# A change to a kernel

A Trainium2 kernel in raw Bass. Each change is traced through the code before it is run; then its result is given, and at the end why.

## The inputs

From the reference program:

~~~python
D_MODEL = 1024
BATCH = 1
SEQ = 256
DEPTH = 1
EPS = 1e-6
GRID_W = 64
D_MIX = D_MODEL
GLA_HEADS = 4
GLA_DK = 64
GLA_DV = 128
GLA_KEY_WIDTH = GLA_HEADS * GLA_DK
GLA_WIDTH = GLA_HEADS * GLA_DV
GLA_GATE_RANK = 16
GLA_GATE_NORM = 16.0
GLA_CHUNK = 64
ATT_HEADS = 8
ATT_KV_HEADS = 2
ATT_HEAD_DIM = 64
ATT_WIDTH = ATT_HEADS * ATT_HEAD_DIM
ATT_KV_WIDTH = ATT_KV_HEADS * ATT_HEAD_DIM
Q_BLOCK = 128
ROPE_THETA = 10000.0
N_GROUPS = 8
EXPERTS_PER_GROUP = 8
N_EXPERTS = N_GROUPS * EXPERTS_PER_GROUP
TOP_K = 2
D_EXPERT = 512
MOE_BLOCK = 128
IN_SIZES = (GLA_KEY_WIDTH, GLA_KEY_WIDTH, GLA_WIDTH, GLA_WIDTH,
            GLA_GATE_RANK, GLA_GATE_RANK,
            ATT_WIDTH, ATT_KV_WIDTH, ATT_KV_WIDTH)
D_IN = 2336
N_MEM = 256
NORM_EPS = 1e-6
NEG_INF = -1e30
MIX_WIDTH = D_MODEL
MOBA_WIDTH = MIX_WIDTH // 2
RET_WIDTH = MIX_WIDTH - MOBA_WIDTH
MOBA_HEAD_DIM = 64
MOBA_HEADS = MOBA_WIDTH // MOBA_HEAD_DIM
MOBA_BLOCK = 256
MOBA_TOPK = 3
MOBA_Q_BLOCK = 32
def setup_inputs(seed=0):
    out = dict(first_inputs(seed))
    for name, value in second_inputs(seed + 1).items():
        if name != "x":
            out[name + "_2"] = value
    return out
def setup_inputs(seed=0):
    import zlib
    import numpy as np
    out = dict(_drawn_inputs(seed))
    spreads = {}
    factors = {'gla_up_fwd_bias': 2.936,
     'gla_out_gain': 3.78,
     'q_norm_gain': 2.859,
     'k_norm_gain': 2.768,
     'b_group': 4.863,
     'b_expert': 5.897,
     'att_out_gain': 4.025,
     'norm2_gain': 2.816}
    for name, (base, spread) in spreads.items():
        noise = np.random.default_rng([zlib.crc32(name.encode()), seed]).standard_normal(out[name].shape)
        drawn = base * np.exp(spread * noise) if base else spread * noise
        out[name] = __import__('jax').numpy.asarray(drawn.astype(out[name].dtype))
    for name, factor in factors.items():
        out[name] = (out[name] * factor).astype(out[name].dtype)
    return out
~~~

## The kernel

This version passes the check below. Parts that the changes do not touch are left out, as marked.

~~~python
from contextlib import ExitStack
import numpy as np
import concourse.bass as bass
from concourse import mybir
F32 = mybir.dt.float32
I32 = mybir.dt.int32
ALU = mybir.AluOpType
ACT = mybir.ActivationFunctionType
AX = mybir.AxisListType
P = 128
SEQ, D = 256, 1024
TT = SEQ // P
KD = D // P
EPS = 1e-6
GLA_H, GLA_DK, GLA_DV, GLA_CHUNK, GLA_RANK = 4, 64, 128, 64, 16
GATE_NORM = 16.0
GQA_H, GQA_KV, HD = 8, 2, 64
NG, EPG, NE, F_EXP = 8, 8, 64, 512
# ... lines 19 to 24 left out
POST_SLOTS = (2, 3, 4, 5, 0)
# ... lines 26 to 37 left out
RING, SLOT = 6, 4096
TOK = 32
BATCH = 4
NB = NE // BATCH
MAX_ROUNDS = SEQ // TOK
# ... lines 43 to 46 left out
PRE_UNITS = 8
FAR = 4096.0
GQA_PAIRS = [(0, 2), (1, 3), (4, 6), (5, 7)]
MOE_UNITS = [(part, q) for q in range(BATCH) for part in ("gate", "up", "down")]
assert len(MOE_UNITS) == 2 * RING
def shape_constants():
# ... lines 53 to 55 left out
    same = (s // GLA_CHUNK) == (t // GLA_CHUNK)
    half = GLA_CHUNK // 2
# ... lines 58 to 61 left out
    cols = {
# ... lines 63 to 68 left out
        "rounds": np.tile(TOK * np.arange(1, MAX_ROUNDS), (P, 1)),
# ... lines 70 to 83 left out
    at, n = {}, 0
    for name, a in cols.items():
        at[name] = (n, n + a.shape[1])
# ... lines 87 to 110 left out
def build(nc, t_in, consts, out):
    c1_at, c2_at = consts["c1_at"], consts["c2_at"]
    with ExitStack() as ctx:
# ... lines 114 to 116 left out
        for signal, stages in (
# ... lines 118 to 124 left out
            for group in stages.split():
                names = group.split("+")
                for i, stage in enumerate(names):
# ... lines 128 to 152 left out
        def S(name):
            name = counted.get(name, (name,))[0]
            if name not in sems:
                sems[name] = ctx.enter_context(nc.semaphore(name))
            return sems[name]
        def at(name, value):
            _, base, stride = counted.get(name, (name, 0, 1))
            return S(name), base + stride * value
# ... lines 161 to 167 left out
        big = sb("big", 6144)
# ... lines 169 to 175 left out
        stat = sb("stat", 128)
# ... lines 177 to 183 left out
        ident = C1("ident")
        bank = [ctx.enter_context(nc.psum_tensor(f"bank{i}", [P, 512], F32)) for i in range(8)]
# ... lines 186 to 190 left out
        proj = big[:, 0:TT * D_IN].rearrange("p (t c) -> p t c", t=TT)
# ... lines 192 to 205 left out
        small = big[:, TT * D_IN:6144]
# ... lines 207 to 219 left out
        negmax = stat[:, 64:80]
        esum = stat[:, 80:96]
        ersum = stat[:, 96:112]
        cut_at = [0]
        def cut(n):
            cut_at[0] += n
            return big[:, cut_at[0] - n:cut_at[0]]
        w_route = aux[:, 6144:6144 + KD * 72].rearrange("p (k e) -> p k e", k=KD)
        b_route = aux[:, 6720:6792]
        y_batch = cut(D)
        temps_at = [0]
        def temp(n):
            temps_at[0] += n
            return y_batch[:, temps_at[0] - n:temps_at[0]]
        logits = temp(2 * 72).rearrange("p (t e) -> p t e", t=TT)
        rt = [temp(128).rearrange("p (t e) -> p t e", t=TT) for _ in range(3)]
        r8 = [temp(16).rearrange("p (t e) -> p t e", t=TT) for _ in range(6)]
        rg = [temp(16).rearrange("p (t e) -> p t e", t=TT) for _ in range(4)]
        rs = [temp(TT) for _ in range(12)]
        picked = cut(2 * NE).rearrange("p (t e) -> p t e", t=TT)
        gate_of = cut(2 * NE).rearrange("p (t e) -> p t e", t=TT)
        place = cut(TT * (NE + BATCH)).rearrange("p (t e) -> p t e", t=TT)
# ... lines 242 to 252 stand in the diff
        proj2 = big[:, :].rearrange("p (t c) -> p t c", t=TT)
        xn_flat = xn[:, :, :].rearrange("p t d -> p (t d)")
        c_kT = aux[:, 4096:6144].rearrange("p (k s) -> p k s", k=KD)
        c_v = aux[:, 0:2048].rearrange("p (t d) -> p t d", t=TT)
        mem = row_gain
        cv_weights = [aux[:, k * D:(k + 1) * D] for k in range(4)] + [xT_[:, 0:D], xT_[:, D:2 * D], mix_[:, 0:D], mix_[:, D:2 * D]]
        CV_COLS = CK_COLS = D // NB
# ... lines 260 to 266 left out
        in2_scale = stat[:, 112:114]
# ... lines 268 to 285 left out
        c_qT = big[:, 0:2048].rearrange("p (k s) -> p k s", k=KD)
        ffT = big[:, 0:KF * SEQ].rearrange("p (k s) -> p k s", k=KF)
# ... lines 288 to 290 left out
        down_V, down_Q, down_R = row_gain[:, 1, 0:512], row_gain[:, 1, 512:1024], big[:, 5632:6144]
# ... lines 292 to 295 left out
        P4_PARTS = [(DOWN_BANK["P4"], slice(0, 256)), (bank[7], slice(256, 512))]
        LAST_PARTS = [slice(512, 1024), slice(0, 256), slice(256, 512)]
# ... lines 298 to 308 left out
        for u, c in enumerate(IN2_UNITS):
# ... lines 310 to 322 left out
        for n, kn in enumerate(DOWN_UNITS):
# ... lines 324 to 339 left out
        def down_parts(n):
# ... lines 341 to 343 left out
            rows = [down_S[n][:, P * h * i:P * h * (i + 1)].rearrange("p (k s) -> p k s", k=h) for i in range(4)]
            act_rows = [[ffT[:, 4 * n + h * j:4 * n + h * (j + 1), t * P:(t + 1) * P] for j in range(2)] for t in range(TT)]
            return w, sums, rows, act_rows
# ... lines 347 to 356 left out
        def _(sp):
            for t in range(TT):
                sp.dma_start(x[:, t, :], x_rows[:, t, :]).then_inc(S(f"x_in{t}"), 16)
            for g, (c, n) in enumerate(IN_UNITS):
                src = chunks(t_in["w_in"][0])[:, :, c:c + n]
                dst = slot(g)[:, 0:KD * n].rearrange("p (k c) -> p k c", k=KD)
                if g == 0:
                    sp.dma_start(dst[:, 0:4, :], src[:, 0:4, :]).then_inc(S("w1_first"), 16)
                    sp.dma_start(dst[:, 4:8, :], src[:, 4:8, :]).then_inc(S("w1_in0"), 16)
                else:
                    sp.dma_start(dst, src).then_inc(S(f"w1_in{g}"), 16)
# ... lines 368 to 372 left out
            def moe_load(u, expert):
                part, _ = MOE_UNITS[u]
                w = t_in["w_" + part][0, expert].rearrange("e (p k) c -> p (e k c)", p=P)
                sp.dma_start(slot(PRE_UNITS + u), w).then_inc(S(f"moe_in{u % RING}"), 16)
            def last_load(expert):
                w = t_in["w_down"][0, expert].rearrange("e (p k) c -> p (e k c)", p=P)
                dst, h = slot(PRE_UNITS + 2 * RING - 1), SLOT // 2
                sp.dma_start(dst[:, 0:h], w[:, 0:h]).then_inc(S(f"moe_in{RING - 1}"), 16)
                sp.dma_start(dst[:, h:], w[:, h:]).then_inc(S("moe_half"), 16)
            def moe_slot_free(u, done):
                part, q = MOE_UNITS[u - RING]
                n = done + q + 1 if u >= RING else done - BATCH + q + 1
                sp.wait_ge(*at({"gate": "moe_g", "up": "moe_gu", "down": "moe_d"}[part], n))
            def experts_of(b, u):
                return bass.ds(b * BATCH + MOE_UNITS[u][1], 1)
            rows = chunks(t_in["w_ckv_2"][0])
            def resident(dst, k, n, c, signal):
                sp.dma_start(dst.rearrange("p (k c) -> p k c", k=n), rows[:, k:k + n, c:c + D]).then_inc(S(signal), 16)
# ... lines 391 to 429 left out
            rounds = sp.value_load(rounds_i[0:1, 0:1], min_val=1, max_val=MAX_ROUNDS)
# ... lines 431 to 438 left out
            for u, (src, view, signal, value) in enumerate(post):
                if u < POST_RING:
                    part, q = MOE_UNITS[RING + (POST_SLOTS[u] - G2) % RING]
                    sp.wait_ge(S("moe_d" if part == "down" else "moe_gu"), rounds * NE + (q + 2 - BATCH))
                else:
                    sp.wait_ge(*at(post[u - POST_RING][2], post[u - POST_RING][3]))
                dst = view(post_slot(u))
                if isinstance(src, tuple):
                    for w in range(2):
                        sp.dma_start(dst[:, :, w, :], src[w]).then_inc(S(f"w2_in{u % POST_RING}"), 16)
                else:
                    h = src.shape[1] // 2
                    sp.dma_start(dst[:, 0:h, :], src[:, 0:h, :]).then_inc(S(f"w2_in{u % POST_RING}"), 16)
                    sp.dma_start(dst[:, h:, :], src[:, h:, :]).then_inc(S(f"w2_in{u % POST_RING}"), 16)
# ... lines 453 to 457 left out
        def _(pool):
            def load(dst, src, name):
                pool.dma_start(dst, src).then_inc(S(name), 16)
# ... lines 461 to 474 left out
            def rstd(name, n, width, col, ready):
                pool.wait_ge(*at(f"{name}_ss", ready))
                pool.tensor_scalar(stat[:, col:col + n], stat[:, col:col + n], 1.0 / width, EPS, ALU.mult,
                                   ALU.add).then_inc(S("pool_chain"), 1)
# ... lines 479 to 540 left out
            rstd_tile("of", 0, 56)
            pool.wait_ge(*at("last_ss", 2))
            pool.tensor_tensor(stat[:, 117:118], stat[:, 114:115], stat[:, 115:116], ALU.add).then_inc(S("pool_chain"), 1)
            pool.wait_ge(*at("pool_chain", pool_chain[0] + 1))
            pool.tensor_scalar(stat[:, 117:118], stat[:, 117:118], 1.0, EPS, ALU.mult, ALU.add).then_inc(S("pool_chain"), 1)
            pool.wait_ge(*at("pool_chain", pool_chain[0] + 2))
            pool.wait_ge(*at("last_ss", 3))
            pool.tensor_tensor(stat[:, 116:117], stat[:, 116:117], stat[:, 117:118], ALU.add).then_inc(S("pool_chain"), 1)
            pool.wait_ge(*at("pool_chain", pool_chain[0] + 3))
            pool.tensor_tensor(stat[:, 57:58], stat[:, 116:117], C1("neghalf", 0, 1), ALU.pow).then_inc(S("of_rstd"), 1)
        @block.tensor
        def _(pe):
# ... lines 553 to 596 left out
            def cross_attention(lag):
# ... lines 598 to 607 left out
                def turn(n):
# ... lines 609 to 655 left out
            for t in range(TT):
                pe.wait_ge(*at(f"x_in{t}", 16))
                transposes("n1", x, t, 4 + 2 * t)
                if t == 0:
                    pe.wait_ge(*at("firstgain_in", 16))
                    pe.transpose(bank[3][:, 0:KD], gain_rows[0:KD, :], ident[0:KD, 0:KD]).then_inc(S("colgain_tp"), 1)
# ... lines 662 to 668 left out
            pe.transpose(bank[7][:, 0:7 * KD], gain_rows, ident[0:7 * KD, 0:7 * KD]).then_inc(S("colgain_tp"), 1)
# ... lines 670 to 868 left out
            def gather(it, half):
                pe.wait_ge(*at("moe_sel", it + 1))
                for k in range(4 * half, 4 * half + 4):
                    for t in range(TT):
                        i = pe.matmul(bank[2 + half][:, (k % 4) * P:(k % 4 + 1) * P], xn[:, t, k * P:(k + 1) * P],
                                      sel[:, t, :], start=(t == 0), stop=(t == TT - 1))
                i.then_inc(S("moe_xg_mm"), 1)
            for half in range(2):
                gather(0, half)
            pe.wait_ge(*at("rounds_ready", 1))
            rounds = pe.value_load(rounds_i[0:1, 0:1], min_val=1, max_val=MAX_ROUNDS)
            with pe.Fori(0, rounds) as c, pe.Fori(0, NB) as b:
                it = c * NB + b
                def arrive(part, q):
                    u = MOE_UNITS.index((part, q))
                    pe.wait_ge(*at(f"moe_in{u % RING}", it * 32 + 16 * (u // RING + 1)))
                def hidden(part, q, dst, signal):
                    arrive(part, q)
                    w = slot(PRE_UNITS + MOE_UNITS.index((part, q))).rearrange("p (k c) -> p k c", k=KD)
                    for k in range(KD):
                        if (part, q, k) == ("gate", 0, 4):
                            pe.wait_ge(*at("moe_xg_v", it + 1))
                        for j in range(4):
                            i = pe.matmul(dst[TOK * j:TOK * (j + 1), 0:P], xg[:, k, TOK * q:TOK * (q + 1)],
                                          w[:, k, j * P:(j + 1) * P], start=(k == 0), stop=(k == KD - 1),
                                          tile_position=(0, TOK * j))
                    i.then_inc(S(signal), 1)
                def memory_rows(q):
                    t, keys = q % 2, q // 2
                    weights, n, c = (ck_weights, CK_COLS, P + t * CK_COLS) if keys else (cv_weights, CV_COLS, t * CV_COLS)
                    if q == 0:
                        pe.wait_ge(*at("cvw_in", 48))
                        pe.wait_ge(*at("moe_v_ev", it + 1))
# ... lines 902 to 906 left out
                def down(q):
                    arrive("down", q)
                    w = slot(PRE_UNITS + MOE_UNITS.index(("down", q))).rearrange("p (k c) -> p k c", k=4)
                    pe.wait_ge(*at("moe_hT", it * BATCH + q + 1))
                    if q >= 2:
                        pe.wait_ge(*at("moe_y_a", it * (2 * BATCH) + 2 * q - 2))
                        pe.wait_ge(*at("moe_y_v", it * (2 * BATCH) + 2 * q - 2))
                    for k in range(4):
                        if (q, k) == (BATCH - 1, 2):
                            pe.wait_ge(*at("moe_half", it * 16 + 16))
                        for m in range(4):
                            i = pe.matmul(bank[6 + q % 2][TOK * m:TOK * (m + 1), 0:SEQ],
# ... lines 919 to 956 stand in the diff
                post_wait(pe, g)
                linear(name, T, lhsT, u, unit_of(g))
            def out_linear(name, T, g, next_T):
                for t in range(TT):
                    wait_T(T, t)
                    for u in range(2):
                        if t == 0:
                            post_wait(pe, g + u)
# ... lines 965 to 971 stand in the diff
                    post_wait(pe, u)
                    w = unit_of(u)
                    for t in range(TT):
                        if u == 0:
                            wait_T("pm", t)
                        else:
# ... lines 978 to 989 left out
            pe.wait_ge(S("moe_v_ev"), rounds * NB + 1)
            for part, steps in enumerate((11, 11)):
                if part == 1:
                    pe.wait_ge(*at("ck_ev", 2))
                for half in range(2):
                    for j in range(2):
                        for t in range(TT):
                            i = pe.transpose(bank[6 + half][:, j * SEQ + t * P:j * SEQ + (t + 1) * P],
                                             moe_k[:, t, (4 * part + 2 * half + j) * P:(4 * part + 2 * half + j + 1) * P], ident)
# ... lines 999 to 1001 left out
            for w, c0 in enumerate((C_MQ, C_MK)):
                for r in range(4):
                    for t in range(TT):
                        i = pe.transpose(bank[2 + 2 * w + r // 2][:, (r % 2) * SEQ + t * P:(r % 2) * SEQ + (t + 1) * P],
                                         proj2[:, t, c0 + r * P:c0 + (r + 1) * P], ident)
# ... lines 1007 to 1022 left out
            def moba_turn(n):
# ... lines 1024 to 1026 left out
                for c in range(4):
                    i = pe.transpose(bank[4][:, c * P:(c + 1) * P], m_probs[:, n % 2, c * P:(c + 1) * P], ident)
# ... lines 1029 to 1046 left out
            def mix2_transposes(t):
                pe.wait_ge(*at("mix2_n", t + 1))
                for k in range(4):
                    i = pe.transpose(bank[4 + 2 * t + k // 2][:, (k % 2) * P:(k % 2 + 1) * P], mix[:, t, 512 + k * P:512 + (k + 1) * P], ident)
# ... lines 1051 to 1070 left out
            for n in range(8):
# ... lines 1072 to 1079 left out
                if n == 5:
                    pe.wait_ge(*at("rope", 2))
                    for w, c0 in enumerate((C_RQ, C_RK)):
                        for r in range(2):
                            for t in range(TT):
                                i = pe.transpose(bank[6 + w][:, r * SEQ + t * P:r * SEQ + (t + 1) * P],
                                                 proj2[:, t, c0 + r * P:c0 + (r + 1) * P], ident)
# ... lines 1087 to 1103 left out
            for t in range(TT):
                pe.wait_ge(*at(f"in2_ev{t}", 6))
                pe.wait_ge(*at("moba_o", t + 1))
                for u in range(2):
# ... lines 1108 to 1111 left out
                    product("out2", xT, u, t, unit_of(6 + u), third=(lambda: transposes("pc", xn, 0)) if (t, u) == (1, 1) else None,
                            rows=mix2_rows)
# ... lines 1114 to 1212 left out
            for part in range(2):
                down_product(4, "P4", part, part + 1)
                down_product(5, "P4", part, part + 1).then_inc(S("down_fin"), 1)
        @block.scalar
        def _(act):
# ... lines 1218 to 1227 left out
            def square(name, src, col, junk, t):
                A(junk[:, t, :], src[:, t, :], ACT.Square, accum_out=stat[:, col + t:col + t + 1]
                  ).then_inc(S(f"{name}_ss"), 1)
            def evac_T(name, gain=None, dst=xT, tiles=range(TT), b0=(4, 6)):
                for t in tiles:
                    act.wait_ge(*at(f"{name}_tp", t + 1))
                    src = bank[b0[t]]
                    if gain is None:
                        i = A(dst[:, 0:4, t * P:(t + 1) * P], src[:, :].rearrange("p (k s) -> p k s", k=4), ACT.Copy)
                    else:
                        for k in range(4):
                            i = A(dst[:, k, t * P:(t + 1) * P], src[:, k * P:(k + 1) * P], ACT.Copy,
# ... lines 1240 to 1244 left out
            for r, name in enumerate(("g_pre_mix_2", "g_mem_2", "g_pre_cross_2", "g_pre_ffn_2",
# ... lines 1246 to 1253 left out
            def in_evac(u):
                c, n = IN_UNITS[u]
                act.wait_ge(*at("in_mm", 2 * u + 1))
                A(proj[:, 0, c:c + n], bank[0][:, 0:n], ACT.Copy, scale=stat[:, 0:1]).then_inc(S("in_ev0"), 1)
# ... lines 1258 to 1287 left out
            A(gqT[:, :, :].rearrange("p r s -> p (r s)"), bank[5][:, :], ACT.Copy, scale=GLA_DK ** -0.5
              ).then_inc(S("gqkT"), 1)
            act.wait_ge(*at("gqa_tp", 1))
            for r in range(2):
                A(gqa_qT[:, 2 * r:2 * r + 2, :].rearrange("p r s -> p (r s)"), bank[2 + r][:, :], ACT.Copy,
                  scale=HD ** -0.5).then_inc(S("gqa_T"), 1)
            def gqa_exp(n):
# ... lines 1295 to 1297 left out
                for j, h in enumerate(GQA_PAIRS[n % 4]):
# ... lines 1299 to 1302 left out
            def gla_copies(t):
                act.wait_ge(*at("gla_o", t + 1))
                for odd in range(2):
                    src = bank[6 + odd][:, 0:2 * P].rearrange("p (r d) -> p r d", r=2)
                    for dst, f, name in ((o_gla[:, t, :], ACT.Copy, "gla_oc"), (gate_tmp[:, 1, t, :], ACT.Square, "gla_sq")):
                        A(dst.rearrange("p (r o d) -> p r o d", r=2, o=2)[:, :, odd, :], src, f).then_inc(S(name), 1)
# ... lines 1309 to 1329 left out
            for t in range(TT):
# ... lines 1331 to 1334 left out
                A(xn[:, t, :].rearrange("p (k q) -> p q k", k=KD), x[:, t, :].rearrange("p (q k) -> p q k", k=KD), ACT.Copy,
                  scale=stat[:, 4 + t:5 + t]).then_inc(S("n2_n"), 1)
# ... lines 1337 to 1341 left out
            def gathered(it):
                act.wait_ge(*at("moe_xg_mm", it * 2 + 1))
                for k in range(4):
                    i = A(xg[:, k, :], bank[2][:, k * P:(k + 1) * P], ACT.Copy, scale=moe_gain[:, k:k + 1])
                i.then_inc(S("moe_xg_a"), 1)
            gathered(0)
            act.wait_ge(*at("rounds_ready", 1))
            rounds = act.value_load(rounds_i[0:1, 0:1], min_val=1, max_val=MAX_ROUNDS)
# ... lines 1350 to 1356 stand in the diff
                    homes = [(home, kept.rearrange("p (t c) -> p t c", t=TT)) for home, kept in homes]
                    if q == 2:
                        act.wait_ge(*at("cvw_in", 48))
                        act.wait_ge(*at("ckw_in", 96))
                        for home, kept in homes:
                            A(kept, home, ACT.Copy)
                    act.wait_ge(*at("moe_g", it * BATCH + q + 1))
                    A(eg[:, q % 2, :], bank[q % 2][:, 0:P], ACT.Silu).then_inc(S("moe_e"), 1)
                    if q == BATCH - 1:
# ... lines 1366 to 1372 stand in the diff
                        for home, kept in homes:
# ... lines 1374 to 1380 stand in the diff
                for u in range(n):
                    act.wait_ge(*at(f"{name}_mm", 2 * u + 1))
                    A(dst_of(u), bank_of(u), ACT.Copy, scale=scale).then_inc(S(f"{name}_ev0"), 1)
            def two_chunks(dst, j):
                return dst[:, 2 * j:2 * j + 2, :].rearrange("p k s -> p (k s)")
            squares("pm", x, 38, mix, lambda t: act.wait_ge(*at("x_final", t + 1)))
            def in2_evac(u):
# ... lines 1388 to 1390 left out
                A(proj2[:, 0, IN2_UNITS[u]:IN2_UNITS[u] + 512], bank[0][:, :], ACT.Copy, scale=in2_scale[:, 0:1]).then_inc(S("in2_ev0"), 1)
            def moba_exp(n):
# ... lines 1393 to 1395 left out
                for j, h in enumerate(heads):
# ... lines 1397 to 1401 left out
            for n in range(4):
                act.wait_ge(*at("k_tp", 1 + n // 2))
                A(c_kT[:, 2 * n:2 * n + 2, :].rearrange("p k s -> p (k s)"), bank[6 + n % 2][:, :], ACT.Copy
                  ).then_inc(S("ck_ev"), 1)
            in2_evac(1)
            for r in range(2):
                act.wait_ge(*at("m_tp", r + 1))
                A(two_chunks(m_qT, r), bank[2 + r][:, :], ACT.Copy, scale=HD ** -0.5).then_inc(S("m_T"), 1)
# ... lines 1410 to 1417 left out
            A(two_chunks(r_qT, 0), bank[6][:, :], ACT.Copy).then_inc(S("r_T"), 1)
            in2_evac(5)
            for t in range(TT):
                act.wait_ge(*at("ret_o", t + 1))
                A(r_square[:, t, :], bank[6 + t][:, :], ACT.Square).then_inc(S("ret_sq"), 1)
                A(ret_o[:, t, :], bank[6 + t][:, :], ACT.Copy).then_inc(S("ret_oc"), 1)
# ... lines 1424 to 1427 left out
            for t in range(TT):
                gate(t)
                act.wait_ge(*at("mix2_tp", t + 1))
                A(xT[:, 4:6, t * P:(t + 1) * P], bank[4 + 2 * t][:, 0:2 * P].rearrange("p (k s) -> p k s", k=2), ACT.Copy
                  ).then_inc(S("mix2_Ta"), 1)
            def y_half(name, t):
                for u in range(2):
                    act.wait_ge(*at(f"{name}_mm", 2 * u + t + 1 if name == "down" else 2 * t + u + 1))
                    A(y[:, t, 512 * u:512 * (u + 1)], bank_y(name, u, t)[:, :], ACT.Copy).then_inc(S(f"{name}_ev{t}"), 1)
# ... lines 1437 to 1450 left out
            def cross_evac(t):
                act.wait_ge(*at("cross_pv", CROSS_H * t + 2))
                A(xT[:, 0:4, t * P:(t + 1) * P], cross_bank(t, 0)[:, :].rearrange("p (k s) -> p k s", k=4), ACT.Copy
# ... lines 1454 to 1471 left out
            def gate_up_turned(i):
                j = 2 * (GU_FIRST + i)
                act.wait_ge(*at("gs_tp", i + 1))
                A(ffT[:, j:j + 2, :].rearrange("p k s -> p (k s)"), bank[7][:, :], ACT.Copy).then_inc(S("ff_h"), 2)
            act.wait_ge(*at("ff_h", 4))
            for i in range(GU_SEVEN):
# ... lines 1478 to 1481 left out
                A(p1, gate_up_bank(i, 0), ACT.Copy).then_inc(S("gs_act"), 1)
# ... lines 1483 to 1487 left out
                A(p7, gate_up_bank(i, 2), ACT.Copy).then_inc(S("gs_act"), 1)
# ... lines 1489 to 1491 left out
                A(p5, gate_up_bank(i, 3), ACT.Copy).then_inc(S("gs_act"), 1)
# ... lines 1493 to 1495 left out
            A(down_p1, DOWN_BANK["P1"][:, :], ACT.Copy).then_inc(S("down_p1"), 1)
            y_square("down", "of", 56, 0)
            for n, c in enumerate(LAST_PARTS):
                act.wait_ge(*at("down_ev1", n + 1))
                A(xn[:, 1, c], y[:, 1, c], ACT.Square, scale=D ** -0.5, accum_out=stat[:, 114 + n:115 + n]).then_inc(S("last_ss"), 1)
        @block.vector
        def _(dve):
# ... lines 1503 to 1509 left out
            def scaled(name, src, col, gain=None, dst=xn, signal=None, tiles=range(TT)):
                for t in tiles:
                    dve.wait_ge(*at(f"{name}_rstd", t + 1))
                    r = stat[:, col + t:col + t + 1]
                    if gain is None:
                        i = V.tensor_scalar(dst[:, t, :], src[:, t, :], r, None, ALU.mult)
# ... lines 1516 to 1569 left out
            link(V.tensor_tensor(qk, qk, gqa_tmp, ALU.add))
            dve.wait_ge(*at("gqa_rstd", 1))
            r = stat[:, 16:16 + TT * NH].rearrange("p (t h) -> p t h", t=TT).unsqueeze(3).to_broadcast([P, TT, NH, HD])
# ... lines 1573 to 1580 left out
            def gla_keys(i4):
                di, r = i4 // 2, i4 % 2
                dve.wait_ge(*at("sum_exp", i4 + 1))
                last = slice(63, 128, 64) if di == 0 else slice(0, 128, 64)
# ... lines 1585 to 1594 left out
            def gla_states(di):
                dve.wait_ge(*at("gla_kv", di + 1))
                for n in range(3):
                    ch = n if di == 0 else 3 - n
                    for i4 in (2 * di, 2 * di + 1):
                        if n == 0:
                            i = V.tensor_copy(state[:, i4, 0, :], kv_of(i4, ch))
                        else:
                            i = V.scalar_tensor_tensor(state[:, i4, n, :], state[:, i4, n - 1, :],
                                                       chunk_decay[:, i4, ch:ch + 1], kv_of(i4, ch),
                                                       ALU.mult, ALU.add)
# ... lines 1606 to 1626 left out
            def gla_squares_sum(t):
                dve.wait_ge(*at("gla_sq", 2 * (t + 1)))
                V.tensor_reduce(stat[:, 8 + 4 * t:12 + 4 * t], gate_tmp[:, 1, t, :].rearrange("p (h d) -> p h d", h=GLA_H),
                                AX.X, ALU.add).then_inc(S("gla_ss"), 1)
            def gla_norm(t):
                dve.wait_ge(*at("gla_rstd", t + 1))
                og = o_gla[:, t, :].rearrange("p (h d) -> p h d", h=GLA_H)
                link(V.tensor_tensor(og, og, stat[:, 8 + 4 * t:12 + 4 * t].unsqueeze(2).to_broadcast([P, GLA_H, GLA_DV]), ALU.mult))
                link(V.tensor_tensor(og, og, gla_gain.unsqueeze(1).to_broadcast([P, GLA_H, GLA_DV]), ALU.mult))
            def mix_tile(t):
                dve.wait_ge(*at("att_rstd", t + 1))
                V.scalar_tensor_tensor(mix[:, t, 512:1024], o_att[:, t, :], stat[:, 2 + t:3 + t], att_gain, ALU.mult, ALU.mult)
# ... lines 1639 to 1688 left out
            def add_out(name, t, u):
                xs = x[:, t, 512 * u:512 * (u + 1)]
                dve.wait_ge(*at(f"{name}_mm", 2 * t + u + 1))
                V.tensor_tensor(xs, xs, bank[(2 * u + t) % 4][:, :], ALU.add).then_inc(S(f"{name}_ev{t}"), 1)
            add_out("out", 0, 0)
            add_out("out", 0, 1)
            add_out("out", 1, 0)
# ... lines 1696 to 1702 stand in the diff
            V.memset(stat[:, 124:125], 0.0).then_inc(S("moe_v_ev"), 1)
            V.memset(stat[:, 126:127], 0.0).then_inc(S("moe_half"), 16 * (NB - 1))
            V.memset(first_round, 1.0)
            V.tensor_copy(slots_now, C1("slot"))
            lg, le = logits[:, :, 0:NG], logits[:, :, NG:]
            def over(v, n):
                return v.unsqueeze(2).to_broadcast([P, TT, n])
            def pick(t):
                dve.wait_ge(*at("route_mm", t + 1))
                dve.wait_ge(*at("n2_rstd", t + 1))
                link(V.scalar_tensor_tensor(logits[:, t, :], bank[t][:, 0:72], stat[:, 4 + t:5 + t], b_route, ALU.mult, ALU.add))
# ... lines 1714 to 1721 left out
                link(V.tensor_reduce(r8[0][:, t, :], own_group.rearrange("p g e -> p e g"), AX.X, ALU.add))
# ... lines 1723 to 1728 left out
                link(V.tensor_reduce(r8[3][:, t, :], above, AX.X, ALU.add))
# ... lines 1730 to 1735 left out
            link(V.tensor_scalar(rt[0], picked, FAR, -FAR, ALU.mult, ALU.add))
            V.tensor_tensor(rg[0], lg, over(rs[0], NG), ALU.subtract).then_inc(S("route_d"), 1)
            for t in range(TT):
                dve.wait_ge(*at("place_mm", t + 1))
                i = V.tensor_tensor(place[:, t, 0:NE], bank[2 + t][:, 0:NE], rt[0][:, t, :], ALU.add)
            link(i)
            def select(b):
                for t in range(TT):
                    i = V.tensor_tensor(sel[:, t, :].rearrange("p (q j) -> p q j", q=BATCH),
                                        slots_now.unsqueeze(1).to_broadcast([P, BATCH, TOK]),
                                        place[:, t, b].unsqueeze(2).to_broadcast([P, BATCH, TOK]), ALU.is_equal)
                i.then_inc(S("moe_sel"), 1)
            select(slice(0, BATCH))
            V.tensor_scalar(place[:, :, NE:], place[:, :, 0:BATCH], -float(TOK), None, ALU.add)
# ... lines 1750 to 1754 left out
            link(V.tensor_scalar(rounds_f[0:1, 0:7], C1("rounds")[0:1, :], rs[2][0:1, 0:1], 1.0, ALU.is_lt, ALU.add,
# ... lines 1756 to 1758 left out
            V.tensor_reduce(rs[3], rg[1], AX.X, ALU.add)
            dve.wait_ge(*at("route_e", 2))
            link(V.tensor_tensor(r8[1], r8[4], r8[5], ALU.mult))
            link(V.tensor_reduce(rs[4], r8[1], AX.X, ALU.add))
# ... lines 1763 to 1765 left out
            rounds = dve.value_load(rounds_i[0:1, 0:1], min_val=1, max_val=MAX_ROUNDS)
            def gathered(it):
                dve.wait_ge(*at("moe_xg_mm", it * 2 + 2))
                V.tensor_tensor(xg[:, 4:8, :], bank[3][:, :].rearrange("p (k s) -> p k s", k=4),
                                moe_gain[:, 4:8].unsqueeze(2).to_broadcast([P, 4, P]), ALU.mult).then_inc(S("moe_xg_v"), 1)
            gathered(0)
            dve.wait_ge(*at("gates", 1))
# ... lines 1773 to 1778 stand in the diff
                            sel_gate[:, t, :].rearrange("p (q j) -> p q j", q=BATCH),
                            sel[:, t, :].rearrange("p (q j) -> p q j", q=BATCH),
                            gate_of[:, t, bass.ds(b * BATCH, BATCH)].unsqueeze(2).to_broadcast([P, BATCH, TOK]),
                            ALU.mult)
                    i.then_inc(S("moe_selg"), 1)
                    dve.wait_ge(*at("moe_xg_mm", it * 2 + 2))
                    dve.wait_ge(*at("moe_selg", it + 1))
                    select(bass.ds(b * BATCH + BATCH, BATCH))
                    for q in range(BATCH):
                        dve.wait_ge(*at("moe_e", it * BATCH + q + 1))
                        dve.wait_ge(*at("moe_gu", it * BATCH + q + 1))
                        V.tensor_tensor(hx[:, q % 2, :, :].rearrange("p j f -> p f j"),
                                        eg[:, q % 2, :].rearrange("p (f j) -> p f j", j=4),
                                        bank[5][:, 0:P].rearrange("p (f j) -> p f j", j=4),
                                        ALU.mult).then_inc(S("moe_h"), 1)
                        dve.wait_ge(*at("moe_h", it * BATCH + q + 1))
                        V.transpose(hT[:, q % 2, :], hx[:, q % 2, :, :].rearrange("p j f -> p (j f)")
# ... lines 1796 to 1817 stand in the diff
                for u in range(n):
                    dve.wait_ge(*at(f"{name}_mm", 2 * u + 2))
                    if scale is None:
                        i = V.tensor_copy(dst_of(u), bank_of(u))
                    else:
                        i = V.tensor_scalar(dst_of(u), bank_of(u), scale, None, ALU.mult)
                    i.then_inc(S(f"{name}_ev1"), 1)
            def two_chunks(dst, j):
                return dst[:, 2 * j:2 * j + 2, :].rearrange("p k s -> p (k s)")
# ... lines 1827 to 1835 left out
            def rope(c0, nh, hw, name):
# ... lines 1837 to 1841 left out
                for n, (a, b) in enumerate(((lo, cos), (hi, sin), (hi, cos), (lo, sin))):
# ... lines 1843 to 1845 left out
                V.tensor_tensor(hi, tmp[2], tmp[3], ALU.add).then_inc(S("rope"), 1)
            def moba_max(n):
# ... lines 1848 to 1853 left out
                link(V.tensor_tensor(p, bank[2 + n % 2][:, :].rearrange("p (j s) -> p j s", s=w),
                                     C2("causal", 2 * P - w, 2 * P).unsqueeze(1).to_broadcast([P, len(heads), w]), ALU.add))
                V.tensor_reduce(negmax[:, c:c + 2 * len(heads) - 1:2], p, AX.X, ALU.max, negate=True
                                ).then_inc(S("moba_nm"), 1)
            def moba_scale(n):
                t, heads = MOBA_GROUPS[n]
                w, c = (t + 1) * P, MOBA_H * t + heads[0]
                c = slice(c, c + 2 * len(heads) - 1, 2)
                dve.wait_ge(*at("moba_exp", n + 1))
                link(V.reciprocal(ersum[:, c], esum[:, c]))
                for j, h in enumerate(heads):
# ... lines 1865 to 1925 left out
            for t in range(TT):
                dve.wait_ge(*at("ret_sq", t + 1))
                V.tensor_reduce(stat[:, 40 + RET_H * t:40 + RET_H * (t + 1)],
                                r_square[:, t, :].rearrange("p (h d) -> p h d", h=RET_H), AX.X, ALU.add).then_inc(S("ret_ss"), 1)
            for t in range(TT):
# ... lines 1931 to 1937 left out
                link(V.tensor_tensor(ro, ro, stat[:, 40 + RET_H * t:40 + RET_H * (t + 1)].unsqueeze(2)
# ... lines 1939 to 1950 left out
            def add_normed(of, col, signal, t, parts=1):
                dve.wait_ge(*at(f"{of}_rstd", t + 1))
                for n in range(parts):
                    c = slice(n * D // parts, (n + 1) * D // parts)
                    V.scalar_tensor_tensor(x[:, t, c], y_gained[:, c], stat[:, col + t:col + t + 1], x[:, t, c],
                                           ALU.mult, ALU.add).then_inc(S(signal), 1)
# ... lines 1957 to 2045 left out
            for i in range(GU_SEVEN):
# ... lines 2047 to 2074 left out
                V.tensor_tensor(c12, p1, gate_up_bank(i, 3), ALU.add).then_inc(S("gs_dve"), 1)
# ... lines 2076 to 2129 left out
~~~

## The check

Each version is built for the chip and then run in the instruction-level simulator with its race detector on. The run must end, and the outputs must be finite and agree with the reference within bounds. A version can fail by a data race, a semaphore race, a deadlock, NaN or inf, wrong values, a read of memory that it has not written, or a refusal by the build. The simulator fills memory that was never written with NaN and refuses most reads of bytes that still belong to an earlier tile.

## Change 1, to the kernel above

~~~diff
--- before.py
+++ after.py
@@ -242,11 +242,14 @@
         slots_now = cut(TOK)
         rounds_f = cut(8)
         sel = cut(2 * P).rearrange("p (t s) -> p t s", t=TT)
-        sel_gate = cut(2 * P).rearrange("p (t s) -> p t s", t=TT)
-        sel_gateT = cut(2 * P)
+        sel_T = cut(4 * P)
+        sel_gate = sel_T[:, 0:2 * P].rearrange("p (t s) -> p t s", t=TT)
+        sel_lastT = sel_T[:, 0:2 * P]
+        sel_gateT = sel_T[:, 2 * P:4 * P]
         xg = cut(KD * P).rearrange("p (k s) -> p k s", k=KD)
         eg = cut(2 * P).rearrange("p (i c) -> p i c", i=2)
         hx = cut(2 * P).rearrange("p (i j f) -> p i j f", i=2, j=4)
+        y_last = big[:, cut_at[0] - 3 * P:cut_at[0] - P]
         hT = cut(2 * P).rearrange("p (i c) -> p i c", i=2)
         ck_rows = big[:, cut_at[0]:cut_at[0] + 2 * D]
         assert cut_at[0] + 2 * D <= 6144
@@ -919,38 +922,60 @@
                                           hT[:, q % 2, TOK * k:TOK * (k + 1)], w[:, k, SEQ * m:SEQ * (m + 1)],
                                           start=(k == 0), stop=(k == 3), tile_position=(0, TOK * m))
                     i.then_inc(S("moe_d"), 1)
+                def combine_three(n, dst):
+                    t, half = n // 2, n % 2
+                    pe.matmul(dst[:, :], sel_gateT[0:3 * TOK, t * P:(t + 1) * P],
+                              y_batch[0:3 * TOK, half * 512:(half + 1) * 512], start=True, stop=True
+                              ).then_inc(S("moe_cmb"), 1)
                 pe.wait_ge(*at("moe_xg_a", it + 1))
                 for q in range(BATCH):
                     if q < 2:
-                        pe.wait_ge(*at("moe_xadd", it * 4 + 1 + q))
+                        pe.wait_ge(*at("moe_xadd", it * 8 + 5 + q))
                     hidden("gate", q, bank[q % 2], "moe_g")
                     if q == 0:
                         pe.wait_ge(*at("moe_selg", it + 1))
                         for t in range(TT):
-                            i = pe.transpose(bank[5][:, t * P:(t + 1) * P], sel_gate[:, t, :], ident)
+                            pe.transpose(bank[5][:, SEQ + t * P:SEQ + (t + 1) * P], sel_gate[:, t, :], ident)
+                            for m in range(4):
+                                i = pe.matmul(bank[5][TOK * m:TOK * (m + 1), t * P:(t + 1) * P], sel_gate[:, t, 3 * TOK:4 * TOK],
+                                              ident, start=True, stop=True, tile_position=(0, TOK * m))
                         i.then_inc(S("moe_selT_tp"), 1)
                         pe.wait_ge(*at("moe_selT", it + 1))
                     if q == 2:
                         memory_rows(2)
+                    if q == 1:
+                        pe.wait_ge(*at("moe_xadd", it * 8 + 8))
+                        gather(it + 1, 0)
                     if q == 3:
-                        pe.wait_ge(*at("moe_xadd", it * 4 + 4))
-                        gather(it + 1, 0)
+                        pe.wait_ge(*at("moe_y_a", it * (2 * BATCH) + 2 * q))
+                        pe.wait_ge(*at("moe_y_v", it * (2 * BATCH) + 2 * q))
+                        combine_three(0, bank[0])
+                        combine_three(1, bank[6])
                     hidden("up", q, bank[5], "moe_gu")
                     if q < 2:
                         memory_rows(q)
                     if q == 2:
                         memory_rows(3)
+                        gather(it + 1, 1)
                     if q == 3:
-                        gather(it + 1, 1)
+                        pe.wait_ge(*at("moe_xadd", it * 8 + 9))
+                        combine_three(2, bank[0])
+                        pe.wait_ge(*at("moe_xadd", it * 8 + 10))
+                        combine_three(3, bank[6])
                     down(q)
-                for n in range(4):
-                    t, half = n // 2, n % 2
-                    if n < 2:
-                        pe.wait_ge(*at("moe_y_a", it * (2 * BATCH) + 2 * BATCH - 1 + half))
-                        pe.wait_ge(*at("moe_y_v", it * (2 * BATCH) + 2 * BATCH - 1 + half))
-                    pe.matmul(bank[n][:, :], sel_gateT[:, t * P:(t + 1) * P],
-                              y_batch[:, half * 512:(half + 1) * 512], start=True, stop=True
-                              ).then_inc(S("moe_cmb"), 1)
+                pe.wait_ge(*at("moe_y_a", it * (2 * BATCH) + 2 * BATCH))
+                pe.wait_ge(*at("moe_y_v", it * (2 * BATCH) + 2 * BATCH))
+                pe.wait_ge(*at("moe_xadd", it * 8 + 11))
+                pe.wait_ge(*at("moe_xg_a", it + 2))
+                pe.wait_ge(*at("moe_xg_v", it + 2))
+                for turn in range(2):
+                    for n, m in enumerate((0, 2, 1, 3) if turn == 0 else (1, 3, 0, 2)):
+                        rows = slice(TOK * m, TOK * (m + 1))
+                        i = pe.matmul(bank[n][:, SEQ * (m % 2):SEQ * (m % 2 + 1)],
+                                      sel_lastT[rows, (n // 2) * P:(n // 2 + 1) * P], y_last[rows, :],
+                                      start=True, stop=True, tile_position=(TOK * m, 0))
+                        if turn == 1:
+                            i.then_inc(S("moe_cmb"), 1)
             def unit_of(g):
                 return post_slot(g).rearrange("p (k c) -> p k c", k=KD)
             def post_linear(name, T, lhsT, u, g):
@@ -965,7 +990,7 @@
                         product(name, xT, u, t, unit_of(g + u),
                                 third=(lambda: transposes(next_T, xn, 0)) if (t, u) == (1, 1) else None)
             for t in range(TT):
-                pe.wait_ge(S("moe_xadd"), rounds * (4 * NB) + 2 + 2 * t)
+                pe.wait_ge(S("moe_xadd"), rounds * (8 * NB) + 6 + 2 * t)
                 transposes("pm", x, t, 4 + 2 * t)
             def in2_products():
                 for u in range(6):
@@ -1350,7 +1375,7 @@
             with act.Fori(0, rounds) as c, act.Fori(0, NB) as b:
                 it = c * NB + b
                 act.wait_ge(*at("moe_selT_tp", it + 1))
-                A(sel_gateT, bank[5][:, 0:SEQ], ACT.Copy).then_inc(S("moe_selT"), 1)
+                A(sel_T, bank[5][:, 0:2 * SEQ], ACT.Copy).then_inc(S("moe_selT"), 1)
                 for q in range(BATCH):
                     rows_at = bass.ds(b * CV_COLS, CV_COLS)
                     homes = [(moe_v[:, :, rows_at], kept_v), (moe_k[:, :, rows_at], kept_k)]
@@ -1366,7 +1391,9 @@
                         act.wait_ge(*at("moe_gu", it * BATCH + BATCH))
                         gathered(it + 1)
                     act.wait_ge(*at("moe_d", it * BATCH + q + 1))
-                    for m in (0, 2):
+                    if q == BATCH - 1:
+                        A(y_last[0:64, :], bank[7][0:64, 0:SEQ], ACT.Copy).then_inc(S("moe_y_a"), 2)
+                    for m in (0, 2) if q < BATCH - 1 else ():
                         A(y_batch[TOK * q:TOK * (q + 1), SEQ * m:SEQ * (m + 1)],
                           bank[6 + q % 2][TOK * m:TOK * (m + 1), 0:SEQ], ACT.Copy).then_inc(S("moe_y_a"), 1)
                     if q == BATCH - 1:
@@ -1374,7 +1401,7 @@
                             i = A(home, kept, ACT.Copy)
                         i.then_inc(S("moe_v_ev"), 1)
             for t in range(TT):
-                act.wait_ge(S("moe_xadd"), rounds * (4 * NB) + 2 + 2 * t)
+                act.wait_ge(S("moe_xadd"), rounds * (8 * NB) + 6 + 2 * t)
                 square("fin", x, 6, mix, t)
                 evac_T("pm", 1, tiles=(t,))
             def evac_even(name, n, dst_of, bank_of, scale=1.0):
@@ -1696,7 +1723,7 @@
             evac_T("n2", 5, tiles=(0,), b0=(4, 4))
             add_out("out", 1, 1)
             evac_T("n2", 5, tiles=(1,), b0=(4, 4))
-            V.memset(stat[:, 120:121], 0.0).then_inc(S("moe_xadd"), 4)
+            V.memset(stat[:, 120:121], 0.0).then_inc(S("moe_xadd"), 8)
             V.memset(stat[:, 122:123], 0.0).then_inc(S("moe_g"), 1)
             V.memset(stat[:, 125:126], 0.0).then_inc(S("moe_gu"), 1)
             V.memset(stat[:, 123:124], 0.0).then_inc(S("moe_d"), 1)
@@ -1773,6 +1800,12 @@
             with dve.Fori(0, rounds) as c:
                 with dve.Fori(0, NB) as b:
                     it = c * NB + b
+                    def add_part(n, part, k=0):
+                        xs = x[:, n // 2, (n % 2) * 512:(n % 2 + 1) * 512]
+                        dve.wait_ge(*at("moe_cmb", it * 8 + k + n + 1))
+                        if k:
+                            dve.wait_ge(*at("moe_xadd", it * 8 + 8 + n + 1))
+                        V.tensor_tensor(xs, xs, part[:, :], ALU.add).then_inc(S("moe_xadd"), 1)
                     dve.wait_ge(*at("moe_sel", it + 1))
                     for t in range(TT):
                         i = V.tensor_tensor(
@@ -1796,22 +1829,25 @@
                                     ).then_inc(S("moe_hT"), 1)
                         if q == BATCH - 1:
                             gathered(it + 1)
+                            add_part(2, bank[0])
+                            add_part(3, bank[6])
                         dve.wait_ge(*at("moe_d", it * BATCH + q + 1))
-                        for m in (1, 3):
+                        if q == BATCH - 1:
+                            V.tensor_copy(y_last[64:P, :], bank[7][64:P, 0:SEQ]).then_inc(S("moe_y_v"), 2)
+                        for m in (1, 3) if q < BATCH - 1 else ():
                             V.tensor_copy(y_batch[TOK * q:TOK * (q + 1), SEQ * m:SEQ * (m + 1)],
                                           bank[6 + q % 2][TOK * m:TOK * (m + 1), 0:SEQ]).then_inc(S("moe_y_v"), 1)
                         if q == 2:
                             for n, kept in enumerate((kept_v, kept_k)):
                                 V.copy_predicated(kept, first_round.bitcast(I32), bank[4][:, n * P:(n + 1) * P])
+                            add_part(0, bank[0])
+                            add_part(1, bank[6])
                     for n in range(4):
-                        t, half = n // 2, n % 2
-                        xs = x[:, t, half * 512:(half + 1) * 512]
-                        dve.wait_ge(*at("moe_cmb", it * 4 + n + 1))
-                        V.tensor_tensor(xs, xs, bank[n][:, :], ALU.add).then_inc(S("moe_xadd"), 1)
+                        add_part(n, bank[n], 4)
                 V.memset(first_round, 0.0)
                 V.tensor_scalar(slots_now, slots_now, float(TOK), None, ALU.add).then_inc(S("moe_round"), 1)
                 dve.wait_ge(*at("moe_round", c + 1))
-            dve.wait_ge(*at("moe_xadd", rounds * (4 * NB) + 4))
+            dve.wait_ge(*at("moe_xadd", rounds * (8 * NB) + 8))
             V.memset(stat[:, 121:122], 0.0).then_inc(S("moe_x"), 1)
             dve.wait_ge(*at("finalgain_in", 16))
             def evac_odd(name, n, dst_of, bank_of, scale=None):
~~~

### Trace

1. The diff, in order.
 - Layout: `sel_gate` (2P) and `sel_gateT` (2P) become one `sel_T` of 4P. `sel_lastT` aliases `sel_gate`. `y_last` aliases 256 columns around the eg/hx boundary.
 - PE: four extra selector matmuls per t go into bank 5. `combine_three` goes to banks 0 and 6, the gathers move to q=1 and q=2, and a two-turn row-tiled combine goes to banks 0..3. The `moe_xadd` values are rescaled.
 - PE and ACT after the loop: the `8 * NB` waits.
 - ACT: a 512-column copy into `sel_T`, and `y_last[0:64]` with +2 on `moe_y_a`.
 - DVE: initial +8, `add_part`, `y_last[64:P]` with +2 on `moe_y_v`, eight adds per trip.

2. Layout. 2P+2P is replaced by 4P, so nothing after it moves. When `y_last` is formed the cursor stands after hx, so `cut_at-3P : cut_at-P` is `eg[:,1,:]` followed by `hx[:,0]`. hT is cut later and is not touched.

3. Are the `sel_T` contents right? The transposes write bank 5 columns 256+128t. The selector matmuls use `sel_gate[:, t, 96:128]` (K=128, M=32) against `ident`, giving [32,128] at quadrant m, columns 128t. `A(sel_T, bank[5][:, 0:2 * SEQ])` puts columns 0:256 in `sel_lastT` and 256:512 in `sel_gateT`. All 128 partitions and 512 columns are written first. Later `start=True` matmuls in the bank clear bits, not data, as the Trainium skill's PSUM page states, and nothing accumulates across them. The contents match.

4. Does ACT overwrite `sel_gate` while PE still reads it? `moe_selT_tp` is attached to the last selector matmul, and the skill's TensorE page says matmuls complete in program order. ACT waits for it. In the next trip DVE writes `sel_gate` over `sel_lastT`. Before that, `add_part(n, bank[n], 4)` waited for moe_cmb up to 8it+8, which the last PE reader raises. Both directions are ordered.

5. moe_cmb counts. `combine_three` raises it four times (8it+1..4), turn 1 four times (8it+5..8), and turn 0 none. `add_part` waits 8it+n+1 and 8it+4+n+1. Its n-th late wait follows the second write of bank n on the in-order PE.

6. moe_xadd counts. The memset gives 8 and each trip adds 8, so trip it starts at 8it+8. The adds bring n=0,1 to 8it+9,10 (DVE q=2), n=2,3 to 8it+11,12 (q=3), and the late four to 8it+13..16.
 - PE at q=0 and q=1 waits 8it+5 and 8it+6, the previous trip's late adds from banks 0 and 1. Then 8it+8 comes before the gather to bank 2. For it=0 the memset meets all of these.
 - it=1: 13, 14 and 16, which are the late adds n=0, n=1 and n=3 of trip 0.
 - Last: with N trips, N=rounds*16, the total is 8N+8. The wait `rounds * (8 * NB) + 6 + 2 * t` is 8N+6 (tile 0 finished) and 8N+8.
 The old raw and `at` values agree with base 0 for this name. The counted table itself is left out.

7. Do the banks at q=3 collide? `combine_three(0, bank[0])`: bank 0 last held gate q=2, whose Silu precedes moe_e, hx, moe_hT, and `down(2)` waited for that. `combine_three(1, bank[6])`: `down(2)` wrote bank 6, and the waits for moe_y_a and moe_y_v at 8it+6 cover its evacuation (2 per q, three q). Combine 2 waits 8it+9 and combine 3 waits 8it+10, so each bank has been read. Gate q=3 is in bank 1 and up q=3 in bank 5.

8. Can this order lock? DVE ends q=2 waiting for moe_cmb 8it+1 and 8it+2. PE issues those after gate q=3, needing moe_y values raised before that wait. PE then issues up q=3 and waits for 8it+9, which DVE raises. DVE at q=3 needs moe_e, moe_gu 4it+4 and moe_xg_mm 2it+4; the gathers were issued at q=1 and q=2. It raises moe_hT and then waits moe_cmb 8it+3,4, issued by PE before `down(3)`. After that moe_d arrives. ACT at q=3 needs moe_gu and moe_d only. No cycle appears.

9. Moved gathers. `gather(it+1, 0)` needs moe_sel it+2. DVE selects before its q loop, after moe_xg_mm 2it+2, which was reached earlier. Bank 2: its reader `gathered(it)` is covered by moe_xg_a it+1 and its late add by 8it+8. Bank 3 at q=2: moe_xg_v it+1 was waited in gate q=0, k=4. The xg overwrite still waits for moe_gu 4it+4 on both ACT and DVE.

10. `y_last`. ACT takes bank 7 partitions 0:64 and DVE 64:128, which are different quadrants, which the PSUM page allows. Is `eg[:,1]` or `hx[:,0]` still live? eg of q=3 is read by the hx multiply, and hx slot 0 by the q=2 transpose. Both precede moe_hT and so moe_d 4it+4, which both writers wait for. The next writes there, hx slot 0 (after moe_gu) and eg slot 1 (after moe_g), follow later PE work, hence follow the PE read of `y_last`. PE itself waits for 8it+8 on both y semaphores: 6+2.

11. The final combine. Turn 0 pairs (n,m) are (0,0),(1,2),(2,1),(3,3); turn 1 are (0,1),(1,3),(2,0),(3,2). Bank n=2t+half thus receives m=2*half and 2*half+1 at columns 256*(m%2). y_last row block m holds output columns 256m, so positions agree. Its operands start at partition 32m, matching `tile_position=(TOK * m, 0)`.
 The PSUM page warns of two row tiles writing one bank at once. Bank 0 gets row tile 0, then row tile 1. Row tile 1 is busy with bank 2's turn-0 matmul, issued after bank 0's, so in-order completion has bank 0's first write finished. Bank 1's second write needs row tile 3, the last one issued in turn 0. Banks 2 and 3 start after that by program order.

12. Bank freedom before it. Bank 0: 8it+11. Bank 1: Silu q=3 through moe_hT. Banks 2 and 3: moe_xg_a and moe_xg_v at it+2. Bank 6's last add is at 8it+12; the next `down(0)` comes after the wait for 8it+13. After the loop, pm tile 1 uses banks 6 and 7 at 8N+8.

13. The x adds. Late adds wait for 8it+8+n+1, their early counterpart. Early adds wait for moe_cmb from a PE that passed 8it+8, so the same-engine read-after-write is covered, as the VectorE page requires. `y_batch[96:128]` is no longer written, but `combine_three` reads only `[0:3 * TOK]`, rows written at q=0..2. Its rewrite follows the next moe_d.

14. No fault was found in the printed lines. The riskiest access is the second-turn write of banks 0..3 from another row tile; the permuted `(1, 3, 0, 2)` order with in-order matmul completion closes it. What remains is an unseen moe_xadd reader or a builder limit on row tiles. The forecast is a pass.

Verdict before the run: it passes the check (chance of passing: 86 in 100).

### Result

The version failed with a data race.

~~~text
PsumBankConflict: PSUM bank conflict (core 0): PE WRITE(bank0) and the earlier PE WRITE(bank0) both use PSUM bank 0, partitions 0-31, and nothing orders them: the earlier instruction is PE instruction #816 and engine PE is only synchronized with PE instructions through #815. PSUM collision: two Tensor Engine matmuls from different row tiles (stationary operands at SBUF partitions 0 and 32, tiling mode 32x128) write the same PSUM bank quadrant (partitions 0-127 and 0-127) without ordering. The PE array runs different row tiles of one tiling mode concurrently; on trn2 this is NRT error 1004 (PSUM_COLLISION) at 4 or more fp32 columns per matmul and silently wrong sums at 1-2 columns.
Prior Instruction I-1628 :  PE Matmult wait:S[moe_xg_v]>=R[PE_tmp_1280] out=[dt.float32@bank0_set:[[512, 128], [1, 256]]] in=[dt.float32@big_set+3376:[[6144, 32], [1, 256]], dt.float32@big_set+1712:[[6144, 32], [1, 128]]] start_tensor_calc=True stop_tensor_calc=True tile_size=(32, 128) tile_position=(0, 0) 
Current Instruction I-1632 :  PE Matmult out=[dt.float32@bank0_set+256:[[512, 128], [1, 256]]] in=[dt.float32@big_set+199984:[[6144, 32], [1, 256]], dt.float32@big_set+198320:[[6144, 32], [1, 128]]] start_tensor_calc=True stop_tensor_calc=True tile_size=(32, 128) tile_position=(32, 0)  update:S[moe_cmb]++1
~~~

## Trying a fix

The message names two PE writes of bank 0: I-1628 at `tile_position=(0, 0)`, columns 0:256, and I-1632 at (32, 0), columns 256:512. They are `n=0` of turns 0 and 1, with `m=0` and `m=1`. PE is synchronized only through #815, while I-1628 is #816. Turn 0 raises nothing and no wait stands before turn 1. Step 11 relies on in-order completion, but different row tiles run concurrently. The change's `for turn in range(2)` loop sets this off; banks 1, 2 and 3 repeat it. The repair tried here supplies a completion wait between turns. One increment on turn 0's last matmul covers all four, and `moe_cmb` already belongs to this chain. It then rises nine times a trip: 4 early, 1 between turns, 4 late. Its `add_part` waits must follow.

~~~diff
--- before.py
+++ after.py
@@ -975,6 +975,8 @@
                                       sel_lastT[rows, (n // 2) * P:(n // 2 + 1) * P], y_last[rows, :],
                                       start=True, stop=True, tile_position=(TOK * m, 0))
-                        if turn == 1:
+                        if turn == 1 or n == 3:
                             i.then_inc(S("moe_cmb"), 1)
+                    if turn == 0:
+                        pe.wait_ge(*at("moe_cmb", it * 9 + 5))
             def unit_of(g):
                 return post_slot(g).rearrange("p (k c) -> p k c", k=KD)
@@ -1803,5 +1805,5 @@
                     def add_part(n, part, k=0):
                         xs = x[:, n // 2, (n % 2) * 512:(n % 2 + 1) * 512]
-                        dve.wait_ge(*at("moe_cmb", it * 8 + k + n + 1))
+                        dve.wait_ge(*at("moe_cmb", it * 9 + k + n + 1))
                         if k:
                             dve.wait_ge(*at("moe_xadd", it * 8 + 8 + n + 1))
@@ -1844,5 +1846,5 @@
                             add_part(1, bank[6])
                     for n in range(4):
-                        add_part(n, bank[n], 4)
+                        add_part(n, bank[n], 5)
                 V.memset(first_round, 0.0)
                 V.tensor_scalar(slots_now, slots_now, float(TOK), None, ALU.add).then_inc(S("moe_round"), 1)
~~~

PE starts turn 1 only at `moe_cmb` 9it+5, which turn 0's last matmul raises, so no bank meets two unordered row tiles. Early adds wait for 9it+1 to 9it+4 and late adds for 9it+6 to 9it+9; `moe_xadd` stays at eight a trip. The wait needs only earlier PE work, so it cannot lock. Risks are a left-out reader of `moe_cmb` and a later fault hidden by this one. A pass is likely. Chance of passing: 86 in 100.

The patched version passed the check.

The run confirms the wait, its nine increments a trip and the renumbered adds together; the two DVE hunks were not tested alone, and no chip ran the patched version. It cures the fault in all four banks. The single wait is coarser than a wait per bank: the second write of bank 0 also waits for turn 0's writes of banks 1 to 3, so the two turns no longer overlap. The two-turn combine stays.

## Why change 1 failed

The rule is in the message and the Trainium skill's PSUM page: different row tiles may not write one bank at once, and software must order them; disjoint columns do not help. Before the change one matmul over all 128 rows wrote each combine bank, so row tiles did not meet there. The skill measures such collisions as error 1004 or wrong sums, but whether this order overlaps on a chip was not run; harm is unclear.

The trace in hindsight. Step 11 quoted the right hazard and then dismissed it: "in-order completion has bank 0's first write finished". It assumed that a row tile takes its next matmul only after the previous one has completed. The TensorE page says the reverse: the drain of one matmul overlaps the fill of the next, and matmuls on different row tiles start about 4 ns apart. Ordered ends do not forbid simultaneous writes. The PSUM page's line that PSUM writes land in issue order is not applied by the checker across row tiles.

The printed code showed it: no `pe.wait_ge` between the turns and no increment on turn 0. Two further lines are unsound likewise as orderings of the writes: "Bank 1's second write needs row tile 3, the last one issued in turn 0" and "Banks 2 and 3 start after that by program order". Step 14 repeated the error by naming the permuted order as the closing line. The `moe_cmb` and `moe_xadd` counts in steps 5 and 6 hold for the failing version; in the patched version `moe_cmb` rises nine times a trip.

Step 8's "ACT at q=3 needs moe_gu and moe_d only" is also false: ACT waits there for `moe_g` before the Silu and for `moe_xg_mm` inside `gathered(it + 1)`. PE raises both before it waits for anything ACT does after them, so the slip hides no lock.

To carry over. When a change has matmuls of one tiling mode with different row positions in `tile_position` write one PSUM bank quadrant, look for a wait on a completion increment that covers the earlier matmul, or an explicit drain between them. Issue order, a permuted order and disjoint columns do not supply that ordering to the checker.
